# A change to a kernel

A Trainium2 kernel in Tile. Each change is traced through the code before it is run; then its result is given, and at the end why.

## The inputs

From the reference program:

~~~python
D_MODEL = 1024
BATCH = 1
SEQ = 2048
DEPTH = 1
DEC_BATCH = 8
DEC_SEQ = 16
PAST_LEN = 512
CHUNK = 64
M_HEADS = 4
M_HEAD_DIM = 128
M_WIDTH = M_HEADS * M_HEAD_DIM
A_Q_HEADS = 8
A_KV_HEADS = 2
A_HEAD_DIM = 64
A_GROUP = A_Q_HEADS // A_KV_HEADS
A_WIDTH = A_Q_HEADS * A_HEAD_DIM
KV_WIDTH = A_KV_HEADS * A_HEAD_DIM
MIX_WIDTH = M_WIDTH + A_WIDTH
IN_WIDTH = 4 * M_WIDTH + 2 * M_HEADS + A_WIDTH + 2 * KV_WIDTH
WINDOW = 128
WIN_CHUNKS = WINDOW // CHUNK
ROPE_THETA = 10000.0
D_FF = 2816
UP_WIDTH = 2 * D_FF
CONV_W = 3
LN_EPS = 1e-5
DEEPNORM_ALPHA = (2 * DEPTH) ** 0.25
DEEPNORM_BETA = (8 * DEPTH) ** -0.25
kernel_name = 'hybrid_mlstm_swa_convffn_stream_step'
_drawn_inputs = setup_inputs
def setup_inputs(seed: int = 0) -> dict:
    key = jax.random.key(seed)
    ks = jax.random.split(key, 24)
    def nrm(k, shape, scale):
        return jax.random.normal(k, shape, jnp.float32) * scale
    return {
        'x_prompt': nrm(ks[0], (BATCH, SEQ, D_MODEL), 1.0),
        'x_sample': nrm(ks[1], (DEC_BATCH, DEC_SEQ, D_MODEL), 1.0),
        'state_mlstm_C': nrm(ks[2], (DEPTH, DEC_BATCH, M_HEADS, M_HEAD_DIM, M_HEAD_DIM), 0.3),
        'state_mlstm_n': nrm(ks[3], (DEPTH, DEC_BATCH, M_HEADS, M_HEAD_DIM), 0.3),
        'state_mlstm_m': nrm(ks[4], (DEPTH, DEC_BATCH, M_HEADS), 1.0),
        'cache_swa_k': nrm(ks[5], (DEPTH, DEC_BATCH, WINDOW, A_KV_HEADS, A_HEAD_DIM), 1.0),
        'cache_swa_v': nrm(ks[6], (DEPTH, DEC_BATCH, WINDOW, A_KV_HEADS, A_HEAD_DIM), 1.0),
        'state_conv': nrm(ks[7], (DEPTH, DEC_BATCH, CONV_W - 1, UP_WIDTH), 1.0),
        'w_in': nrm(ks[8], (DEPTH, D_MODEL, IN_WIDTH), D_MODEL ** -0.5),
        'b_igate': nrm(ks[9], (DEPTH, M_HEADS), 0.1),
        'b_fgate': jnp.linspace(3.0, 6.0, M_HEADS, dtype=jnp.float32)[None, :] + nrm(ks[10], (DEPTH, M_HEADS), 0.1),
        'g_mlstm_norm': 1.0 + nrm(ks[11], (DEPTH, M_WIDTH), 0.02),
        'attn_sinks': nrm(ks[12], (DEPTH, A_Q_HEADS), 0.5),
        'w_out': nrm(ks[13], (DEPTH, MIX_WIDTH, D_MODEL), MIX_WIDTH ** -0.5 * DEEPNORM_BETA),
        'ln1_g': 1.0 + nrm(ks[14], (DEPTH, D_MODEL), 0.02),
        'ln1_b': nrm(ks[15], (DEPTH, D_MODEL), 0.02),
        'w_up': nrm(ks[16], (DEPTH, D_MODEL, UP_WIDTH), D_MODEL ** -0.5),
        'w_conv': nrm(ks[17], (DEPTH, CONV_W, UP_WIDTH), CONV_W ** -0.5),
        'b_conv': nrm(ks[18], (DEPTH, UP_WIDTH), 0.02),
        'w_down': nrm(ks[19], (DEPTH, D_FF, D_MODEL), D_FF ** -0.5 * DEEPNORM_BETA),
        'ln2_g': 1.0 + nrm(ks[20], (DEPTH, D_MODEL), 0.02),
        'ln2_b': nrm(ks[21], (DEPTH, D_MODEL), 0.02),
    }
def setup_inputs(seed=0):
    import zlib
    import numpy as np
    out = dict(_drawn_inputs(seed))
    spreads = {}
    factors = {'g_mlstm_norm': 21.665,
     'attn_sinks': 200.0,
     'ln1_g': 2.758,
     'ln1_b': 2.75,
     'b_conv': 6.948,
     'ln2_g': 25.864,
     'ln2_b': 24.016,
     'cache_swa_k': 6.852,
     'cache_swa_v': 5.457}
    for name, (base, spread) in spreads.items():
        noise = np.random.default_rng([zlib.crc32(name.encode()), seed]).standard_normal(out[name].shape)
        drawn = base * np.exp(spread * noise) if base else spread * noise
        out[name] = __import__('jax').numpy.asarray(drawn.astype(out[name].dtype))
    for name, factor in factors.items():
        out[name] = (out[name] * factor).astype(out[name].dtype)
    return out
~~~

## The kernel

This version passes the check below. Parts that the changes do not touch are left out, as marked.

~~~python
from contextlib import ExitStack, nullcontext
import numpy as np
import concourse.bass as bass
import concourse.tile as tile
from concourse import mybir
F32 = mybir.dt.float32
F32R = mybir.dt.float32r
AF = mybir.ActivationFunctionType
ALU = mybir.AluOpType
AX = mybir.AxisListType
P = 128
D = 1024
KD = D // P
SEQ = 2048
DB = 8
# ... lines 16 to 19 left out
MH = 4
# ... lines 21 to 24 left out
ALPHA = 2.0 ** 0.25
KSCALE = float(np.float32(128.0 ** -0.5))
# ... lines 27 to 30 left out
WB = 4
# ... lines 32 to 35 left out
HT = 2 * P
# ... lines 37 to 43 left out
DUNITS = [range(k, min(k + 2, NK2)) for k in range(0, NK2, 2)]
def _consts():
# ... lines 46 to 55 left out
    half = 32
    inv = (np.float32(10000.0) ** (-np.arange(half, dtype=np.float32) / np.float32(half))).astype(np.float32)
# ... lines 58 to 60 left out
    c["rope"] = rp.reshape(NT, P, 3, half).transpose(1, 0, 2, 3)
# ... lines 62 to 71 left out
def _layout(i):
# ... lines 73 to 76 left out
    a["xq"] = x[:SEQ].reshape(4, 2, HT, 2, 4, P).transpose(0, 3, 1, 5, 4, 2)
# ... lines 78 to 80 left out
    qk = [np.concatenate([w[:, c:c + HT], w[:, 512 + c:512 + c + HT]], 1) for c in (0, HT)]
    wi = np.stack([*qk, qa, w[:, 1536:2048], w[:, 1024:1536]], 0)
    a["wi"] = wi.reshape(NG, 2, 4, P, 2, HT).transpose(0, 4, 1, 3, 2, 5)
# ... lines 84 to 113 left out
def _results(r):
    C = np.ascontiguousarray
    y = r["y"].reshape(TOK, D)
    cp, cs = r["cn_p"], r["cn_s"]
    return (
        C(y[:SEQ].reshape(1, SEQ, D)), C(y[SEQ:].reshape(DB, DS, D)),
        C(cp[:, :, :128].transpose(1, 0, 2)[None, None]), C(cp[:, :, 128].T[None, None]),
        C(r["m_p"].reshape(1, 1, MH)),
        C(r["kv_p"][:, :128].reshape(1, 1, P, 2, 64)), C(r["kv_p"][:, 128:].reshape(1, 1, P, 2, 64)),
        C(r["conv_p"].transpose(2, 1, 0).reshape(1, 1, 2, 2 * FF)),
        C(cs[:, :, :, :128].transpose(2, 1, 0, 3)[None]), C(cs[:, :, :, 128].transpose(2, 1, 0)[None]),
        C(r["m_s"].T[None]),
        C(r["kv_s"][:, :128].reshape(1, DB, DS, 2, 64)), C(r["kv_s"][:, 128:].reshape(1, DB, DS, 2, 64)),
        C(r["conv_s"].transpose(2, 3, 1, 0).reshape(1, DB, 2, 2 * FF)),
# ... lines 128 to 162 left out
class Prog:
    def __init__(self, tc, a):
        self.tc, self.nc, self.a = tc, tc.nc, a
    def pool(self, name, bufs=1, space=None, **kw):
# ... lines 167 to 171 left out
    def split(self, hi, lo, src):
        nc = self.nc
        nc.scalar.copy(hi, src)
        nc.vector.tensor_sub(lo, src, hi.bitcast(F32))
    def mm3(self, out, ah, al, bh, bl, start, stop):
        mm = self.nc.tensor.matmul
        mm(out, ah, bh, start=start, stop=False)
        mm(out, ah, bl, start=False, stop=False)
        mm(out, al, bh, start=False, stop=stop)
    def run(self):
        PS = bass.MemoryType.PSUM
        nb = len(OBLOCKS)
        with ExitStack() as es:
# ... lines 185 to 188 left out
            self.cp = es.enter_context(self.pool("const"))
            self.dp = es.enter_context(self.pool("dram", space=bass.MemoryType.DRAM))
            es.enter_context(self.tc.manual_schedule(engines={mybir.EngineType.PE}))
            self.setup()
            self.wp = es.enter_context(self.pool("wsb"))
            self.dps = es.enter_context(self.pool("dps", 3, PS))
# ... lines 195 to 223 left out
            for i, _ in enumerate(dense):
                if i >= 8:
                    next(first, None)
                if i == 21:
                    self.f_tokens(0, 1, "t1", "t3", 7, "t2", 6)
# ... lines 229 to 249 left out
    def setup(self):
# ... lines 251 to 258 left out
        self.zws = [[dp.tile([1 if g < KEPT else 2, P, 4, HT], F32, name=f"zws{g}_{i}") for i in range(4)] for g in range(NG)]
# ... lines 260 to 269 left out
    def warm_up(self):
        z = self.wp.tile([P, 512], F32R, name="zero", tag="wlo", bufs=WB)
        raw = self.wp.tile([P, 512], F32, name="zraw", tag="wraw", bufs=4)
# ... lines 273 to 279 left out
    def i_begin(self):
# ... lines 281 to 307 left out
        for i in it:
            if i[0] == "p":
                uq.append(i)
# ... lines 311 to 315 left out
        self.us = self.ur = 0
# ... lines 317 to 324 left out
        self.raws.append([None, False])
    def release(self, n):
        self.halves[1] += n
    def half(self, shape):
        n = self.halves[0]
        self.halves[0] += 1
        if self.extra is not None:
            e = (n - self.extra) % (2 * WB + 2)
            if e < 2:
                return self.wx.tile(shape, F32R, name="w", tag="wex", bufs=2)
        self.turn = 1 - self.turn
        return self.wp.tile(shape, F32R, name="w", tag=("wlo", "whi")[self.turn], bufs=WB)
# ... lines 337 to 339 left out
    def raw_slot(self, shape):
        e = [self.wp.tile(shape, F32, name="wraw", tag="wraw", bufs=4), False]
        self.raws.append(e)
# ... lines 343 to 351 left out
    def next_raw(self):
# ... lines 353 to 363 left out
        if u[0] == "p":
            _, b, g, s = u
            quad = {1: (0, 0), 2: (0, 1), 7: (1, 0), 6: (1, 1), 4: (1, 1)}
            if b == 0:
# ... lines 368 to 373 left out
                if (g, s) == (1, 1):
                    e = self.raw_of[g, quad[s]] = [self.tp.tile([P, 4, HT], F32, name="wraw", tag="qk", bufs=2), False]
# ... lines 376 to 379 left out
                else:
                    e = self.raw_slot([P, 4, HT])
# ... lines 382 to 385 left out
            else:
                self.raw_of[u] = e = self.raw_slot([P, 4, HT])
# ... lines 388 to 400 left out
    def next_split(self):
        V = self.nc.vector
        if self.us >= self.ur:
            return False
        u = self.uq[self.us]
# ... lines 406 to 408 left out
        self.us += 1
        if u[0] == "g":
            e = self.raw_of.pop(u)
            w = self.half([P, 2, 2, 288])[:, :, :, :264]
# ... lines 413 to 417 left out
        hi, lo = [self.half([P, 1152 if at else 1024])[:, at:at + 1024] for _ in range(2)]
# ... lines 419 to 430 left out
    def split_first(self, g, s, hi, lo):
        nc, V = self.nc, self.nc.vector
# ... lines 433 to 451 left out
        if n > 1:
# ... lines 453 to 456 left out
            for h, l, src, k in ((xh, xl, x, 0), (xh, xl, x, 1), (hv, lv, fv, 0), (hv, lv, fv, 1),
                                 (hv, lv, fv, 2), (xh, xl, x, 2), (hv, lv, fv, 3), (xh, xl, x, 3)):
                with self.tc.issue_after(after) if after else nullcontext():
                    after = nc.scalar.copy(h[:, k], src[:, k]).ins
# ... lines 461 to 474 left out
    def x_slot(self, s):
        return [self.xp.tile([P, 4, HT], F32R, name=n, tag=f"{n}{s}", bufs=1) for n in ("oh", "ol")]
    def x_raw(self, q):
        return self.xp.tile([P, 4, HT], F32, name="xr", tag=f"xr{q}", bufs=1)
# ... lines 479 to 482 left out
    def x_steps(self, b, *steps):
        nc, V = self.nc, self.nc.vector
        r = lambda q: self.xr[b, q]
        for s in steps:
            if s == "t3":
                self.spare = False
                self.xt = e = self.raw_slot([P, 4, HT]) if b else [self.tp.tile([P, 4, HT], F32, name="xt", tag="qk", bufs=2), False]
                V.tensor_sub(e[0], r(4), r(2))
            elif s == "t2":
                V.tensor_add(self.xt[0], self.xt[0], r(1))
            elif s == "t4":
                V.tensor_sub(r(4), r(3), self.xt[0])
                self.xt[1] = True
            elif s == "t1":
                V.tensor_sub(r(2), r(2), r(1))
            else:
                x = self.xt[0] if s in (7, 6) else r({1: 1, 2: 3, 3: 4, "b12": 2, 5: 2, 4: 4}[s])
                self.hx[b, s] = h, l = self.x_slot(4 if s == "b12" else s)
                nc.scalar.copy(h, x)
                V.tensor_sub(l, x, h.bitcast(F32))
    def x_single(self, *steps):
        nc, V = self.nc, self.nc.vector
        raw = self.single_raw
        for i in steps:
# ... lines 507 to 510 left out
            nc.scalar.copy(t[:, 0], src)
            V.tensor_sub(t[:, 1], src, t[:, 0].bitcast(F32))
        self.hs[5] = self.hs[1]
    def i_first_weights(self):
        for q in ((0, 0), (1, 0), (1, 1), (0, 1)):
            self.raw_of[0, q] = self.raw_slot([P, 4, HT])
    def i_dense(self):
# ... lines 518 to 525 left out
        for k in (slice(0, 2), slice(2, 4)):
# ... lines 527 to 549 left out
        begin = {("p", 0, 0, 1): ["b12"], ("p", 0, 0, 2): [3], ("p", 0, 1, 1): ["t3", 7],
                 ("t", 0, 0, -1): ["t2", 6], ("t", 0, 2, -1): ["t1", 5, "t4"]}
        self.sb, self.trans = {}, None
        passages = [{1: ["load"], 7: ["t3", 7], 6: ["t2", 6], 3: [3, "t4"], 4: ["b12", "t1"]},
                    {1: ["load"], 6: ["t3"], 7: [7, "t2"], 5: [6], 3: [3, "t4"], 4: ["b12", "t1"]}]
        sums = 0
        after = None
        for item in self.items:
# ... lines 558 to 600 left out
            behind = self.i_after(b, g, s)
# ... lines 602 to 619 left out
            with self.tc.issue_after(behind) if behind and b == 0 else nullcontext():
# ... lines 621 to 632 left out
    def i_product(self, b, g, s):
        mm = self.nc.tensor.matmul
        ps = self.ib[{1: 0, 2: 0, 6: 1, 5: 1, 3: 1, 7: 2, 4: 2}[s]]
# ... lines 636 to 638 left out
        for c, k0 in pairs:
            m = slice(c * P, c * P + P)
            o = ps[:, c * HT:(c + 1) * HT]
            for k in (k0, k0 + 1):
                for i, (w, x) in enumerate(((wh, hh), (wh, hl), (wl, hh))):
                    l, r = (w[:, k, m], x[:, k]) if g < 2 else (x[:, k, m], w[:, k])
                    mm(o, l, r, start=s in (1, 7) and c == k == i == 0, stop=k == 3 and i == 2, skip_group_check=True)
            yield 645
        if b == 0 and s in (1, 2, 5, 4):
            if s == 1:
                self.sb[g] = self.bank([P, 512], "psx")
            o = self.sb[g][:, :HT] if s in (1, 2) else self.sb[g][:, HT:]
            xh, xl = self.hs[s][:, 0], self.hs[s][:, 1]
            for k in range(4):
                for i, (w, x) in enumerate(((wh, xh), (wh, xl), (wl, xh))):
                    mm(o, x[:, k], w[:, k], start=s == 1 and k == i == 0, stop=s in (2, 4) and k == 3 and i == 2, skip_group_check=True)
                if k % 2:
                    yield 645
    def i_direct(self, b, ti, e, ps):
        mm = self.nc.tensor.matmul
        for k in range(KD):
# ... lines 660 to 662 left out
            else:
                s = slice(ti % 2 * P, ti % 2 * P + P)
                xh, xl = [t[:, k % 4, s] for t in self.hx[b, (1, 2, "b12", 3)[ti // 2 * 2 + k // 4]]]
            o = ps[:, :264]
            for i, (x, w) in enumerate(((xh, wh), (xh, wl), (xl, wh))):
                mm(o, x, w, start=k == i == 0, stop=k == KD - 1 and i == 2, skip_group_check=True)
            if k % 2:
                yield 645
    def i_keys(self, b, ti, ps):
# ... lines 672 to 674 left out
        nc.scalar.copy(kv, ps[:, 8:264])
        nc.scalar.copy(self.gates[b][:, ti, :], ps[:, :8])
        self.rope(kv[:, :P], t, 1, nc.vector)
        nc.sync.dma_start(self.zkv[t], kv)
    def i_store(self, b, g, i, j, ev):
        nc = self.nc
        v = ev.rearrange("p (c m) -> p c m", c=2)
        if g < 2:
            f = 4 * i + 2 * g
            nc.sync.dma_start(self.zqk[b][f:f + 2, :, j * HT:(j + 1) * HT].rearrange("f p m -> p f m"), v)
        else:
            z = (self.zqa, self.zog, self.zv)[g - 2]
            for c in range(2):
                nc.sync.dma_start(z[IBLOCKS[b][2 * j + c]][:, i * HT:(i + 1) * HT], v[:, c])
    def i_out(self, b, g, i, j, src):
# ... lines 690 to 694 left out
        elif not i:
            nc.scalar.copy(ev, src)
# ... lines 697 to 699 left out
    def i_after(self, b, g, s):
        nc, V = self.nc, self.nc.vector
        A, B, C = self.ib
        copy = lambda d, x: nc.scalar.activation(d, x, AF.Copy, scale=KSCALE) if g < 2 else nc.scalar.copy(d, x)
        def add(u):
            if g < 2:
                V.scalar_tensor_tensor(u, C, KSCALE, u, op0=ALU.mult, op1=ALU.add)
            else:
                V.tensor_add(u, C, u)
        if s == 1 and g == 0:
            return nc.scalar.copy(B, A).ins
        elif s == 6:
            self.u2 = self.zev()
            copy(self.u2, B)
        elif s == 2:
            self.i_out(b, g, 0, 0, A)
        elif s == 5:
            u4 = self.zev()
            copy(u4, B)
            add(u4)
            self.i_out(b, g, 1, 1, u4)
        elif s == 4:
            add(self.u2)
            self.i_out(b, g, 1, 0, self.u2)
            if b == 0:
                self.i_batch(g)
        elif s == 3:
            self.i_out(b, g, 0, 1, B)
            if g + 1 < NG:
                nc.scalar.copy(B, A)
    def i_batch(self, g):
        nc = self.nc
        ps = self.sb.pop(g)
        t = NPT
        ev = self.zev()
        if g == 2:
            nc.scalar.copy(ev, ps)
# ... lines 737 to 739 left out
        if g < 2:
            nc.scalar.copy(ev[:, :HT], ps[:, :HT])
            nc.scalar.activation(ev[:, HT:], ps[:, HT:], AF.Copy, scale=KSCALE)
# ... lines 743 to 747 left out
        else:
            nc.scalar.copy(ev, ps)
        nc.sync.dma_start((self.zog, self.zv)[g - 3][t], ev)
    def i_transposes(self):
# ... lines 752 to 754 left out
        ps = self.bank([P, 4, P], "pxt")
# ... lines 756 to 758 left out
        nc.scalar.copy(out, ps.rearrange("p a b -> p (a b)"))
        z = self.zqk[0][:, :, 4 * P:]
        for i in range(2):
            nc.sync.dma_start(z[4 * i + 2 * g:4 * i + 2 * g + 2].rearrange("f p m -> p f m"),
                              out[:, i * HT:(i + 1) * HT].rearrange("p (f m) -> p f m", f=2))
    def d_sums(self, k, step):
        nc, V = self.nc, self.nc.vector
# ... lines 766 to 771 left out
        if step == 1:
            l, r = slice(0, 512), slice(512, D)
# ... lines 774 to 780 left out
    def rope(self, A, t, nt, adder):
        V = self.nc.vector
        n = A.shape[-1]
        B = self.mp.tile([P, 512], F32, name="rb", tag="rb", bufs=1)[:, :n]
        r, i0 = self.angles[t]
        cos, ms, sin = [r[:, i0:i0 + nt, i:i + 1, :] for i in range(3)]
        w = A.rearrange("p (t x d) -> p t x d", t=nt, d=32)
        h = lambda z, s: z.rearrange("p (t h s d) -> p t h s d", t=nt, s=2, d=32)[:, :, :, s]
        over = lambda z: z.to_broadcast([P, nt, n // (64 * nt), 32])
        V.tensor_mul(h(B, 0), h(A, 1), over(ms))
        V.tensor_mul(h(B, 1), h(A, 0), over(sin))
        V.tensor_mul(w, w, cos.to_broadcast([P, nt, n // (32 * nt), 32]))
        adder.tensor_add(A, A, B)
# ... lines 794 to 800 left out
    def x_pair(self, b, p):
# ... lines 802 to 811 left out
        nc.scalar.copy(h, raw)
        (nc.gpsimd if b < nb - 1 and p % 2 else nc.vector).tensor_sub(l, raw, h.bitcast(F32))
        self.xs.setdefault(b, []).extend((h[:, i], l[:, i]) for i in range(2))
    def group(self, b, tiles, u0, last):
# ... lines 816 to 820 left out
        for r in rounds:
            ps = {i: self.dps.tile([P, 512], F32, name="dps", tag="dps") for i in r}
            for k in range(KD):
# ... lines 824 to 826 left out
                for i in r:
                    s = slice(i * P, i * P + P)
# ... lines 829 to 837 left out
    def bank(self, shape, name):
        self.chains.ask(HOLDS.get(name, 3500))
        return self.tps.tile(shape, F32, name=name, tag="tb")
    def t_setup(self):
        nc, a, tp = self.nc, self.a, self.tp
        def ld(n):
            t = self.one("k_" + n, list(a[n].shape))
# ... lines 845 to 869 left out
        self.C = self.work("C", [P, MH, 129], bufs=2)
        nc.vector.memset(self.C, 0.0)
# ... lines 872 to 877 left out
    def gate_logs(self, b):
# ... lines 879 to 886 left out
        V = nc.vector
        V.scalar_tensor_tensor(e, x, -1.0, x, op0=ALU.mult, op1=ALU.min)
# ... lines 889 to 894 left out
        for c in (15.0, 13.0, 11.0, 9.0, 7.0, 5.0, 3.0):
            V.scalar_tensor_tensor(p, p, 1.0 / c, s2, op0=ALU.add, op1=ALU.mult)
        V.scalar_tensor_tensor(p, p, 1.0, s, op0=ALU.add, op1=ALU.mult)
        V.tensor_scalar_min(x, x, 0.0)
        V.scalar_tensor_tensor(x, p, -2.0, x, op0=ALU.mult, op1=ALU.add)
# ... lines 900 to 903 left out
        ps = self.bank([MH, 2, P], "pgr")
# ... lines 905 to 911 left out
    def y_row(self, i, b, M):
        self.nc.vector.scalar_tensor_tensor(self.ay[i][32:36], b, -1.0, M, op0=ALU.mult, op1=ALU.subtract)
    def m_cols(self, i, mp=None):
        nc = self.nc
        ps = self.bank([P, 40], "pcol")
# ... lines 917 to 934 left out
    def m_chain(self):
# ... lines 936 to 958 left out
        nc.sync.dma_start(self.a["cn_p"], self.C)
    def m_rows(self, t, b, ti):
        V = self.nc.vector
# ... lines 962 to 964 left out
        V.tensor_tensor_scan(bc, lf, self.seg[:, 0], 0.0, op0=ALU.add, op1=ALU.add)
        V.tensor_sub(a_, li, bc)
        V.tensor_tensor_scan(M, self.seg[:, 0], a_, self.mc, op0=ALU.add, op1=ALU.max)
# ... lines 968 to 987 left out
    def m_masked(self, pm, mask):
        dt = self.work("dt", [P, MH, P])
        self.nc.vector.tensor_tensor(dt, pm, mask.rearrange("p (o m) -> p o m", o=1).to_broadcast([P, MH, P]), op=ALU.add)
# ... lines 991 to 1000 left out
        ps = self.bank([P, MH, P], "pscore")
# ... lines 1002 to 1009 left out
        ps = self.bank([P, MH, P], "pkt")
# ... lines 1011 to 1013 left out
    def m_norm(self, num, emt, og):
        nc = self.nc
        V = nc.vector
        s4 = lambda n: self.work(n, [P, MH], bufs=2)
        st = self.work("bst", [P, MH, 6], bufs=2)
        mv = self.work("bmv", [P, MH, 2], bufs=2)
        r, q, s = s4("mr"), s4("mq"), s4("ms")
        for h in range(MH):
            V.bn_stats(st[:, h], num[h // 2][:, h % 2, :P])
            V.bn_aggr(mv[:, h], st[:, h])
# ... lines 1024 to 1026 left out
        for h in range(MH):
            V.scalar_tensor_tensor(hn[:, h], num[h // 2][:, h % 2, :P], mv[:, h, 0:1], og[:, h], op0=ALU.subtract, op1=ALU.mult)
# ... lines 1029 to 1045 left out
        ps = self.bank([P, MH, P], "pht")
# ... lines 1047 to 1052 left out
    def m_tile(self, t, load, i, mp):
        nc = self.nc
        V = nc.vector
# ... lines 1056 to 1064 left out
        ps = self.m_scores(qk)
# ... lines 1066 to 1072 left out
        for j in range(2):
            ps = self.bank([P, 2, 129], "pnum")
            for i in range(2):
                h = 2 * j + i
                nc.tensor.matmul(ps[:, i], sd[:, h], v1[:, h], start=True, stop=False)
                nc.tensor.matmul(ps[:, i], qk[:, h], self.C[:, h], start=False, stop=True)
            num.append(ps)
        Cn = self.work("C", [P, MH, 129], bufs=2)
        for j in range(2):
# ... lines 1082 to 1085 left out
            for i in range(2):
                h = 2 * j + i
                V.scalar_tensor_tensor(Cn[:, h], self.C[:, h], wi[:, h, P - 1:P], ps[:, i], op0=ALU.mult, op1=ALU.add)
        self.C = Cn
# ... lines 1090 to 1130 left out
    def swa(self, t):
        nc = self.nc
        V = nc.vector
# ... lines 1134 to 1139 left out
        if t == 0:
            slots, nk = [0], 1
            mask = self.mswa[:, :P]
            sel = slice(0, 1)
        else:
            slots, nk = sorted([(t - 1) % RING, r]), 2
            mask = self.mswa[:, P:] if slots[1] == r else self.mswa[:, :2 * P]
            sel = slice(slots[0], slots[1] + 1, slots[1] - slots[0])
        N = nk * P
        mix = self.work("mixa", [P, 4, P])
        def scores(j0):
            sink = [x.rearrange("p (k j) -> p k j", k=2)[:, :, j0:j0 + 2] for x in (self.sink, self.nsink)]
            sc = self.work("sc", [P, 4, 2 * P], bufs=2)
            mx, es, sm = [self.work(n, [P, 4], bufs=2) for n in ("amx", "aes", "asm")]
            ps = [self.bank([P, 2, 2, P], "psc") for _ in range(2)]
            for j in range(2):
                for i, (q, k) in enumerate(((qh, self.kh), (qh, self.kl), (ql, self.kh))):
                    for kvh in range(2):
                        rs = slice(64 * kvh, 64 * kvh + 64)
                        nc.tensor.matmul(ps[kvh][:, j, :nk], q[rs, j0 + j], k[rs, sel], start=i == 0, stop=i == 2)
            for kvh in range(2):
                for j in range(2):
                    c = 2 * kvh + j
                    V.tensor_tensor_reduce(out=sc[:, c, :N], in0=ps[kvh][:, j, :nk].rearrange("p a b -> p (a b)"), in1=mask, scale=1.0, scalar=-3e38,
                                           op0=ALU.add, op1=ALU.max, accum_out=mx[:, c:c + 1])
            w = lambda x: x.rearrange("p (k j) -> p k j", k=2)
            V.scalar_tensor_tensor(w(mx), w(mx), -0.125, sink[1], op0=ALU.mult, op1=ALU.min)
            V.tensor_add(w(es), sink[0], w(mx))
            return sc, mx, es, sm
        def exps(sc, mx, es, sm):
            nc.scalar.activation(es, es, AF.Exp)
            for j in range(4):
                nc.scalar.activation(sc[:, j, :N], sc[:, j, :N], AF.Exp, bias=mx[:, j:j + 1], scale=0.125, accum_out=sm[:, j:j + 1])
        def divided(sc, mx, es, sm):
            V.tensor_add(sm, sm, es)
# ... lines 1175 to 1180 left out
        z.append(scores(2))
# ... lines 1182 to 1191 left out
        for kt in range(nk + 1):
            new = self.work("pth", [P, 2, 512], bufs=2) if kt < nk else None
            for kvh in range(2) if kt < nk else ():
# ... lines 1195 to 1197 left out
                nc.scalar.copy(new[:, kvh], pp)
# ... lines 1199 to 1208 left out
        nc.scalar.copy(mix.rearrange("p a b -> p (a b)"), po)
        self.mix_out(t, 4, mix)
    def t_sample(self):
        nc, a = self.nc, self.a
        V = nc.vector
# ... lines 1214 to 1223 left out
        V.tensor_tensor_scan(bc, self.seg[:, 1], lf, 0.0, op0=ALU.mult, op1=ALU.add)
# ... lines 1225 to 1227 left out
        V.tensor_tensor_scan(M, self.seg[:, 2], ar, 0.0, op0=ALU.add, op1=ALU.max)
# ... lines 1229 to 1265 left out
        def weighted(h):
            vws = []
            for tag, b0 in zip((("qh", "ql", "qa"), ("mixa", "v1", "hn"))[h % 2], (0, 3, 6)):
# ... lines 1269 to 1271 left out
                vws.append((vw, b0, nb))
            return vws
        vws = weighted(0)
        for j in range(2):
            ps = self.bank([P, 2, 129], "pnum")
            for i in range(2):
                h = 2 * j + i
                cn = states[h]
                if h + 2 < MH:
                    states.append(state(h + 2))
# ... lines 1282 to 1285 left out
                for bb in (0, 2, 4, 6, 1, 3, 5, 7):
                    rows = slice(bb // 2 * 32, bb // 2 * 32 + 32)
# ... lines 1288 to 1297 left out
            num.append(ps)
# ... lines 1299 to 1307 left out
    def swa_cache(self, half):
        nc, a = self.nc, self.a
        HB = DB // 2
        bs = slice(half * HB, half * HB + HB)
# ... lines 1312 to 1316 left out
    def swa_sample(self, load, kvc):
        nc, a = self.nc, self.a
        V = nc.vector
# ... lines 1320 to 1329 left out
        HB = DB // 2
        sk = self.sinkx.to_broadcast([P, HB])
        for half in range(2):
            bs = slice(half * HB, half * HB + HB)
            kc, vc = kvc
            vn = self.work("pth", [DS, HB, P], bufs=2, name="vn")
            nc.sync.dma_start(vn, self.zkv[t][half * 64:half * 64 + 64, P:].rearrange("(b l) e -> l b e", b=HB))
            sc = self.work("sc", [P, HB, NK], bufs=2, name="scs")
            mx, es, sm = [self.work(n, [P, HB], bufs=2) for n in ("amx", "aes", "asm")]
            for b0 in (0, 2):
                ps = self.bank([P, 2, NK], "pscs")
                for i in range(2):
                    b = half * HB + b0 + i
                    for kvh in range(2):
                        rs = slice(64 * kvh, 64 * kvh + 64)
# ... lines 1345 to 1348 left out
            V.scalar_tensor_tensor(mx, mx, 0.125, sk, op0=ALU.mult, op1=ALU.max)
            V.tensor_sub(es, sk, mx)
            nc.scalar.activation(es, es, AF.Exp)
# ... lines 1352 to 1354 left out
            V.tensor_add(sm, sm, es)
            V.reciprocal(sm, sm)
            nc.gpsimd.tensor_mul(sc, sc, sm.rearrange("p (b o) -> p b o", o=1).to_broadcast([P, HB, NK]))
            if half:
                self.a_load = self.swa_dma(0)
            yield 2700, 6500
            pts = self.work("pth", [P, 2, HB, P], bufs=2, name="pts")
            pp = self.bank([P, HB, P], "ppt")
            pp2 = self.bank([DS, HB, P], "ppt2")
            for i in range(HB):
                nc.tensor.transpose(pp[:, i], sc[:, i, :P], self.ident)
                nc.tensor.transpose(pp2[:, i], sc[:, i, P:], self.ident)
            nc.scalar.copy(pts[:, 0], pp)
            nc.scalar.copy(pts[:DS, 1], pp2)
            yield 860, 2500
            po = self.bank([P, HB, 64], "ppo")
            halves = [slice(64 * kvh, 64 * kvh + 64) for kvh in range(2)]
            for b in range(HB):
                for cs in halves:
                    nc.tensor.matmul(po[cs, b], vc[:, b, cs], pts[:, 0, b, cs], start=True, stop=False)
                for cs in halves:
                    nc.tensor.matmul(po[cs, b], vn[:, b, cs], pts[:DS, 1, b, cs], start=False, stop=True)
            nc.scalar.copy(mix.rearrange("p j (b l) -> p j b l", b=DB)[:, :, bs], po.rearrange("p b (j l) -> p j b l", j=4))
            if half == 0:
                kvc = self.swa_cache(1)
            yield 1900, 500 if half else 7000
        self.mix_out(t, 4, mix)
    def norm_last(self, y, g, bb, dst, st):
        nc, V = self.nc, self.nc.vector
        mv, s = self.stats(y, st)
        for c in (slice(0, 512), slice(512, 1024)):
            V.scalar_tensor_tensor(y[:, c], y[:, c], mv[:, 0:1], g[:, c], op0=ALU.subtract, op1=ALU.mult)
        for c in (slice(0, 512), slice(512, 1024)):
            V.scalar_tensor_tensor(y[:, c], y[:, c], s[:, 0:1], bb[:, c], op0=ALU.mult, op1=ALU.add)
            nc.sync.dma_start(dst[:, c], y[:, c])
    def stats(self, y, st=None):
        nc = self.nc
        V = nc.vector
        half = st is not None
        if not half:
# ... lines 1395 to 1401 stand in the diff
        nc.gpsimd.tensor_tensor(s[:, 0:1], s[:, 1:2], self.mhalf[:, 0:1], op=ALU.pow)
        return mv, s
    def norm(self, y, g, bb, z):
        V = self.nc.vector
        st = self.wp.tile([P, 2, 6], F32, name="lst", tag="lst", bufs=2)
        V.bn_stats(st[:, 0], y[:, :512])
        yield
        mv, s = self.stats(y, st)
        yield
        V.scalar_tensor_tensor(y, y, mv[:, 0:1], g, op0=ALU.subtract, op1=ALU.mult)
        yield
        V.scalar_tensor_tensor(y, y, s[:, 0:1], bb, op0=ALU.mult, op1=ALU.add)
        self.nc.sync.dma_start(z, y)
    def norm_steps(self, y, g, bb, out):
        nc = self.nc
        V, S = nc.vector, nc.scalar
        one = lambda n, w: self.f2.tile([P, w], F32, name=n, tag=n, bufs=3)
        s = one("nst", 4)
        junk = lambda: self.f2.tile([P, D], F32, name="junk", tag="junk", bufs=1)
        yield
        S.activation(junk(), y, AF.Copy, accum_out=s[:, 0:1])
        yield
        V.tensor_scalar_mul(s[:, 1:2], s[:, 0:1], -1.0 / D)
        yield
        S.activation(junk(), y, AF.Square, bias=s[:, 1:2], accum_out=s[:, 2:3])
        yield
        V.tensor_scalar(s[:, 2:3], s[:, 2:3], 1.0 / D, EPS, op0=ALU.mult, op1=ALU.add)
        nc.gpsimd.tensor_tensor(s[:, 3:4], s[:, 2:3], self.mhalf[:, 0:1], op=ALU.pow)
        yield
        V.scalar_tensor_tensor(y, y, s[:, 1:2], g, op0=ALU.add, op1=ALU.mult)
        yield
        V.scalar_tensor_tensor(y, y, s[:, 3:4], bb, op0=ALU.mult, op1=ALU.add)
        nc.sync.dma_start(out, y)
    def o_setup(self):
        self.ln1, self.norms, self.ynext = [], [], []
        for n in ("ln1_g", "ln1_b"):
            t = self.mp.tile([P, D], F32, name="o_" + n, tag="o_" + n)
            self.nc.sync.dma_start(t, self.a[n].to_broadcast([P, D]))
            self.ln1.append(t)
# ... lines 1441 to 1445 left out
    def o_block(self, b):
        nc, nb = self.nc, len(OBLOCKS)
        tiles = OBLOCKS[b]
        ys = self.ynext + [self.o_x(t) for t in tiles[len(self.ynext):]]
        self.ynext = []
        outs = [self.fp.tile([P, D], F32, name="ymix", tag="hst", bufs=2) for _ in tiles] if b == nb - 1 else ys
        for hf in range(2):
            c = slice(hf * 512, hf * 512 + 512)
            steps = 0
            for cost, ti, ps in self.group(b, tiles, 8 * b + 4 * hf, hf == 1):
# ... lines 1456 to 1467 left out
                nc.vector.scalar_tensor_tensor(y[:, c], ys[ti][:, c], ALPHA, ps, op0=ALU.mult, op1=ALU.add)
                if hf and b < nb - 1:
                    self.norms.append(self.norm(y, *self.ln1, self.zh[tiles[ti]]))
# ... lines 1471 to 1477 left out
    def o_late(self):
        nc, V = self.nc, self.nc.vector
        st = []
        for y, t in self.late:
            st.append(self.stats(y))
            yield
        for hf in range(2):
            c = slice(hf * 512, hf * 512 + 512)
# ... lines 1486 to 1490 left out
            for (y, t), (mv, s) in zip(self.late, st):
                V.scalar_tensor_tensor(y[:, c], y[:, c], mv[:, 0:1], gb[:, 0], op0=ALU.subtract, op1=ALU.mult)
                V.scalar_tensor_tensor(y[:, c], y[:, c], s[:, 0:1], gb[:, 1], op0=ALU.mult, op1=ALU.add)
# ... lines 1494 to 1511 left out
    def f_hT(self, b):
# ... lines 1513 to 1525 left out
        for ti in range(len(tiles)):
            for i in range(2):
# ... lines 1528 to 1530 left out
                nc.scalar.copy(R[:, 4 * i:4 * i + 4, ti * P:(ti + 1) * P], ps)
# ... lines 1532 to 1534 left out
    def f_tokens(self, b, *steps):
        V = self.nc.vector
        R, W = self.hraw[b], len(FBLOCKS[b]) * P
        h = W // 2
        r1, r2, r3, r4 = R[:, :4, :h], R[:, :4, h:W], R[:, 4:, :h], R[:, 4:, h:W]
        src = {1: r1, 7: r2, 6: r2, 2: r3, 5: r1, 3: r4, 4: r3}
        for s in steps:
            if s == "t1":
                V.tensor_sub(r1, r2, r1)
            elif s == "t3":
                V.tensor_sub(r2, r4, r2)
            elif s == "t2":
                V.tensor_sub(r2, r4, r1)
            elif s == "t4":
                V.tensor_sub(r3, r3, r2)
            else:
                pool = self.fp if s in (1, 7, 6) else self.f3 if s == 4 else self.f2
                hi = pool.tile([P, 4, 384], F32R, name=f"hh{s}", tag=f"hh{s}", bufs=1)
                lo = pool.tile([P, 4, 384], F32R, name=f"hl{s}", tag=f"hl{s}", bufs=1)
                self.split(hi[:, :, :h], lo[:, :, :h], src[s])
                self.hc[b, s] = hi[:, :, :h], lo[:, :, :h]
    def f_slot(self, dt=F32R):
        self.slot = (self.slot + 1) % 10
        if self.slot < 8:
            return self.wp.tile([P, KD, P], dt, name="uw", tag=("whi", "wlo")[self.slot % 2], bufs=WB)
        return self.wx.tile([P, KD, P], dt, name="uw", tag="wex", bufs=2)
    def f_raw(self, b, j):
        nc = self.nc
        v, g = [self.wp.tile([P, KD, P], F32, name=n, tag="wraw", bufs=4) for n in ("wv", "wg")]
# ... lines 1564 to 1570 left out
        nc, V = self.nc, self.nc.vector
# ... lines 1572 to 1597 left out
            self.split(w[:, 0], w[:, 1], q)
            if i is not None:
                nc.sync.dma_start(keep, w.bitcast(F32))
        self.wc[b, j, s] = w[:, 0], w[:, 1]
        return True
    def f_ups(self, n):
        nc = self.nc
        for _ in range(AHEAD - n):
            self.f_next()
        self.banks = [[pool.tile([P, 512], F32, name=n, tag=n) for _ in range(3)] for pool, n in ((self.fup, "fup"), (self.dps, "dps"))]
        self.f_written(0)
        self.f_tokens(0, 2)
        late = self.o_late()
        nb = len(FBLOCKS)
        nxt = None
        for i, (b, j, s) in enumerate(self.seq):
            if s == 6 and j == 6 and b + 1 < nb:
                nxt = self.f_hT(b + 1)
            if i == 4:
                self.f_written(1)
            if (b, j, s) == (nb - 2, NFF // 2, 6):
                hist = self.f3.tile([P, 2, 2, NFF, DB, 2], F32, name="hist", tag="hist", bufs=1)
                self.sconv, self.convs = hist[:, 0], hist[:, 1]
                nc.sync.dma_start(self.sconv, self.a["sconv"].rearrange("p (v j) b r -> p v j b r", v=2))
            self.f_product(b, j, s)
            while self.made < min(i + 1 + (AHEAD if b == 0 else AHEAD + 2), len(self.seq)):
                self.f_next()
            self.f_after(b, j, s)
            if i < 4:
                self.f_tokens(0, *((5,), (3,), ("t4",), (4,))[i])
            if j >= 2 and s in (6, 5):
                next(late, None)
            if nxt and s in (6, 5):
                next(nxt, None)
            if b + 1 < nb and j == NFF - 1:
                if s == 1:
# ... lines 1634 to 1648 stand in the diff
    def f_product(self, b, j, s):
        h = len(FBLOCKS[b]) * P // 2
        ps = self.banks[j % 2][{1: 0, 2: 0, 6: 1, 5: 1, 3: 1, 7: 2, 4: 2}[s]][:, :h]
        wh, wl = self.wc.pop((b, j, s))
        hh, hl = self.hc[b, s]
        mm = self.nc.tensor.matmul
        for k in range(4):
            for i, (l, r) in enumerate(((wh, hh), (wh, hl), (wl, hh))):
                mm(ps, l[:, k], r[:, k], start=s in (1, 7) and k == 0 and i == 0, stop=k == 3 and i == 2, skip_group_check=True)
    def f_after(self, b, j, s):
        nc, f2 = self.nc, self.f2
        V, S = nc.vector, nc.scalar
        W = len(FBLOCKS[b]) * P
        h = W // 2
        has_s = NPT in FBLOCKS[b]
# ... lines 1664 to 1671 stand in the diff
        if s == 6:
            u = f2.tile([P, 2, 770], F32, name="u", tag="u", bufs=2)
            self.u = u, *[f2.tile([P, 384], F32, name=m, tag=m, bufs=k)[:, :h] for m, k in (("u2", 2), ("u4", 2))]
            nc.gpsimd.tensor_copy(u[:, :, 0:2], self.prev[:, :, j])
            if has_s:
                nc.gpsimd.tensor_copy(u[:, :, 2 + WP:2 + n].rearrange("p v (b l) -> p v b l", b=DB)[:, :, :, 0:2], self.sconv[:, :, j])
        u, u2, u4 = self.u
        us = u[:, :, 2 + WP:2 + n].rearrange("p v (b l) -> p v b l", b=DB) if has_s else None
# ... lines 1680 to 1700 stand in the diff
            S.activation(c[:, v], u[:, v, 2:2 + n], AF.Identity, bias=w[3], scale=w[2])
            for i in (1, 0):
                V.scalar_tensor_tensor(c[:, v], u[:, v, i:i + n], w[i], c[:, v], op0=ALU.mult, op1=ALU.add)
        nc.gpsimd.tensor_copy(self.prev[:, :, j], u[:, :, WP:WP + 2])
        if has_s:
            nc.gpsimd.tensor_copy(self.convs[:, :, j], us[:, :, :, DS:])
        if b == 0:
            nc.sync.dma_start(self.zc[j], c)
            return
        self.f_gate(c, b, j, WP, n)
        i = (b - 1) * NFF + j
        i = i - 2 if 2 <= i < 20 else i - 6 if 24 <= i < 28 else None
        if b and i is not None:
            W0 = len(FBLOCKS[0]) * P
            c = self.f3.tile([P, 2, 768], F32, name="cc", tag="cc", bufs=2)[:, :, :W0]
            nc.sync.dma_start(c, self.zc[i])
            self.f_gate(c, 0, i, W0, W0)
    def f_gate(self, c, b, j, WP, n):
        nc, V = self.nc, self.nc.vector
        W = len(FBLOCKS[b]) * P
        th = self.f3.tile([P, 768], F32, name="th", tag="th", bufs=2)[:, :n]
        nc.scalar.activation(th, c[:, 1], AF.Tanh, scale=0.5)
        V.scalar_tensor_tensor(th, th, 1.0, c[:, 1], op0=ALU.add, op1=ALU.mult)
        V.tensor_mul(th, th, c[:, 0])
        nc.sync.dma_start(self.zf[b][j, :, :WP], th[:, :WP])
        if n > WP:
            nc.sync.dma_start(self.zf[b][j, :, WP:].rearrange("p (b l) -> p b l", b=DB),
                              th[:, WP:].rearrange("p (b l) -> p b l", b=DB)[:, :, 2:])
    def d_begin(self):
        nb = len(FBLOCKS)
        self.dseq = [(b, s, u) for b in range(nb) for s in (DLAST if b == nb - 1 else DORDER) for u in range(len(DUNITS))]
        self.dw, self.df, self.dr, self.in_down = {}, {}, {}, False
        self.nw = self.nt = self.ring = 0
        self.dq = {}
        nu = len(DUNITS)
        for u in range(nu):
            self.d_load(0, 1, u)
            for b in range(nb):
                n = 7 * nu * b + u
                for q, at in ((1, n - 2 * nu + 4), (2, n - nu + 4), (3, n + 4), (4, n + 4)):
                    if b or q > 2:
                        self.dq.setdefault(at, []).append((b, q, u))
# ... lines 1743 to 1745 left out
    def d_load(self, b, q, u):
# ... lines 1747 to 1753 left out
        ks = slice(DUNITS[u][0], DUNITS[u][-1] + 1)
# ... lines 1755 to 1758 left out
    def d_weights(self):
        if self.nw >= len(self.dseq):
            return
        b, s, u = self.dseq[self.nw]
        self.nw += 1
        ks = DUNITS[u]
        m, k0, c0 = {1: (None, 0, 0), 2: (None, NK2, 0), 3: (None, NK2, 512), 5: (0, 0, 0), 7: (0, 0, 512), 4: (1, 0, 0), 6: (1, 0, 512)}[s]
        src = self.a["wdn"] if m is None else self.zt[m]
        src = src[k0 + ks[0]:k0 + ks[-1] + 1, :, c0:c0 + 512].rearrange("k p n -> p k n")
        n = len(ks) * 512
        raw = self.wp.tile([P, 1024], F32, name="wraw", tag="wraw", bufs=4)
        hi, lo = [self.f_slot().rearrange("p a b -> p (a b)") for _ in range(2)]
        v = lambda t: t[:, :n].rearrange("p (a b) -> p a b", b=512)
        self.nc.sync.dma_start(v(raw), src)
        self.split(hi[:, :n], lo[:, :n], raw[:, :n])
        self.dw[b, s, u] = v(hi), v(lo)
    def d_tokens(self):
        if self.nt >= len(self.dseq):
            return
        V = self.nc.vector
        b, s, u = self.dseq[self.nt]
        self.nt += 1
        h, one = self.d_shape(b)
        ks = slice(DUNITS[u][0], DUNITS[u][-1] + 1)
        n = len(DUNITS[u])
        r = {q: self.dr[b, q][:, ks, :h] for q in (1, 2, 3, 4) if (b, q) in self.dr}
        w = self.fp.tile([P, 2, 2, 384], F32R, name="fu", tag=("hh1", "hl1", "hh7", "hl7", "hh6", "hl6")[self.ring % 6], bufs=1)
        self.ring += 1
        if s == 6:
            V.tensor_sub(r[1], r[4], r[1])
        q = {1: 1, 4: 4, 6: 1, 2: 2, 5: 4, 7: 3, 3: 2}[s]
        wide = h + one if s in (1, 2, 3) else h
        self.split(w[:, 0, :n, :wide], w[:, 1, :n, :wide], self.dr[b, q][:, ks, :wide])
        if s == 5 and one:
            self.split(w[:, 0, :n, h:h + one], w[:, 1, :n, h:h + one], self.dr[b, 1][:, ks, h:h + one])
        if s == 4:
            V.tensor_add(r[4], r[3], r[4])
            V.tensor_sub(r[3], r[1], r[3])
        if s == 5:
            V.tensor_sub(r[2], r[2], r[1])
        self.df[b, s, u] = w[:, 0], w[:, 1]
        for l in self.dq.pop(self.nt, ()) if self.in_down else ():
            self.d_load(*l)
    def f_downs(self):
        nc, a, f2 = self.nc, self.a, self.f2
        V, S = nc.vector, nc.scalar
        mm = nc.tensor.matmul
        ln2 = []
        for n in ("ln2_g", "ln2_b"):
            t = self.fp.tile([P, D], F32, name="f_" + n, tag="hst", bufs=2)
            nc.sync.dma_start(t, a[n].to_broadcast([P, D]))
            ln2.append(t)
        self.skew(self.fp, 480)
        self.in_down = True
        for u in range(len(DUNITS)):
            self.d_load(0, 2, u)
        for n in sorted(n for n in self.dq if n <= self.nt):
            for l in self.dq.pop(n):
                self.d_load(*l)
        x = [self.fup.tile([P, 512], F32, name="fht", tag="fht", bufs=2) for _ in range(2)]
        banks = self.banks[0] + self.banks[1] + x
        for bank in x:
            for i in range(4):
                mm(bank[:, i * P:(i + 1) * P], self.ident, self.ident, start=i == 0, stop=i == 3, skip_group_check=True)
        role = {1: (0, 1, 2), 2: (0, 1, 2), 4: (3, 5, 0), 7: (3, 5, 2), 6: (6, 7, 4), 5: (6, 7, 4), 3: (6, 7, 4)}
# ... lines 1824 to 1839 stand in the diff
            ta, tb = (tiles[2 * np_], None) if p == np_ else (tiles[p], tiles[np_ + p])
            if s == 1:
                S.copy(banks[role[6][2 if p == np_ else p]], ps)
# ... lines 1843 to 1849 stand in the diff
                add(tb, 1, ps, True)
            elif s == 7:
                add(tb, 0, ps, False)
                add(tb, 1, ps, False)
                pending.append(finish(tb, b, s))
            elif s == 3:
                add(ta, 1, ps, True)
                pending.append(finish(ta, b, s))
        def add(t, half, ps, first):
            y = ys[t][:, half * 512:half * 512 + 512]
            if first:
                V.scalar_tensor_tensor(y, y, ALPHA, ps, op0=ALU.mult, op1=ALU.add)
            else:
# ... lines 1863 to 1869 stand in the diff
        for g, (b, s, u) in enumerate(self.dseq):
            tiles = FBLOCKS[b]
            h, one = self.d_shape(b)
            np_ = h // P
            ts = [*tiles[:np_], *tiles[2 * np_:]] if s == 1 else tiles[np_:2 * np_] if s == 2 else []
            if 0 <= u - 2 < len(ts):
                t = ts[u - 2]
                ys[t] = f2.tile([P, D], F32, name="yacc", tag="yacc", bufs=6)
                nc.sync.dma_start(ys[t], self.zh[t])
            ops[u] = *self.dw.pop((b, s, u)), *self.df.pop((b, s, u))
            cols = [*range(np_), *([np_] if one and s in (1, 2, 5, 3) else [])]
            last = b == nb - 1 and s == DLAST[-1]
            if not last:
                for p in cols[::-1] if s == 7 else cols:
                    product(s, p, [u])
            elif u == 0:
                cols = cols[::-1]
                for p in cols:
# ... lines 1888 to 1898 stand in the diff
            for f in pending[:2] * (2 if b == nb - 1 and s == DLAST[-1] else 1):
                if next(f, self) is self and f in pending:
                    pending.remove(f)
            while self.nw < min(g + 5, len(self.dseq)):
                self.d_weights()
            while self.nt < min(g + 6, len(self.dseq)):
                self.d_tokens()
def kernel(**inputs):
    import concourse.bacc as bacc
    from concourse.bass_utils import run_bass_kernel_spmd
    arrays = _layout(inputs)
    nc = bacc.Bacc("TRN2", target_bir_lowering=False, num_devices=1, dynamic_dma_scratch_size=2048)
    args = {n: nc.dram_tensor(n, v.shape, F32, kind="ExternalInput").ap() for n, v in arrays.items()}
    for n, s in OUTS.items():
        args[n] = nc.dram_tensor(n, s, F32, kind="ExternalOutput").ap()
    with tile.TileContext(nc) as tc:
        Prog(tc, args).run()
    r = run_bass_kernel_spmd(nc, [arrays], core_ids=[0])
    return _results(r.results[0])
~~~

## The check

Each version is built for the chip and then run in the instruction-level simulator with its race detector on. The run must end, and the outputs must be finite and agree with the reference within bounds. A version can fail by a data race, a semaphore race, a deadlock, NaN or inf, wrong values, a read of memory that it has not written, or a refusal by the build. The simulator fills memory that was never written with NaN and refuses most reads of bytes that still belong to an earlier tile. Tile gives a tile its slot at its first write; tiles of one tag take their slots in the order in which the code first writes them, while other ready work may be reordered; a deadlock over slots is found when the kernel is built. The race detector takes semaphore waits and drains, with what follows from them, as order. Queue order serves between TensorE's matmuls and transposes, except in the row-tile case below; on another engine it does not order a compute instruction's write after an earlier compute instruction's read, whatever the distance. It also counts as data races, when nothing orders them, two engines on one PSUM bank and 32-partition quadrant, reads included; two matmuls from different row tiles of one tiling mode into one bank and quadrant; and two Pool instructions in which different Q7 cores both read or both write the same 16 partitions, the cores being counted from each operand's start partition. A wait on an engine's compute instruction covers its earlier compute instructions. Most reads of SBUF or PSUM bytes last written under another tensor's name are refused, padding included.

## Change 1, to the kernel above

~~~diff
--- before.py
+++ after.py
@@ -1395,7 +1395,7 @@
             st = self.wp.tile([P, 2, 6], F32, name="lst", tag="lst", bufs=2)
         mv = self.wp.tile([P, 2], F32, name="lmv", tag="lmv", bufs=2)
         s = self.wp.tile([P, 2], F32, name="lsc", tag="lsc", bufs=2)
-        for i in range(half, 2):
+        for i in range(half if not half or st.shape[1] == 2 else 2, 2):
             V.bn_stats(st[:, i], y[:, i * 512:(i + 1) * 512])
         V.bn_aggr(mv, st)
         V.tensor_scalar_add(s[:, 1:2], mv[:, 1:2], EPS)
@@ -1634,15 +1634,22 @@
                     for _ in nxt:
                         pass
                     nxt = None
-                self.f_tokens(b + 1, *{1: (1, "t1", "t3"), 7: (7, "t2"), 6: (6,), 2: (2,), 5: (5, "t4"), 3: (3,), 4: (4,)}[s])
+                with self.behind():
+                    self.f_tokens(b + 1, *{1: (1, "t1", "t3"), 7: (7, "t2"), 6: (6,), 2: (2,), 5: (5, "t4"), 3: (3,), 4: (4,)}[s])
             if b == nb - 1 and j == NFF - 3 and s == 6:
                 self.d_begin()
             if b == nb - 1 and j == NFF - 1 and s not in (1, 7):
-                self.d_weights()
-                if s != 4:
-                    self.d_tokens()
+                with self.behind():
+                    self.d_weights()
+                    if s != 4:
+                        self.d_tokens()
         nc.sync.dma_start(self.a["conv_p"], self.prev.rearrange("p v j r -> p (v j) r"))
         nc.sync.dma_start(self.a["conv_s"], self.convs.rearrange("p v j b r -> p (v j) b r"))
+    def behind(self):
+        es = ExitStack()
+        for i in self.gone:
+            es.enter_context(self.tc.issue_after(i.ins))
+        return es
     def f_written(self, i):
         for c in range(4):
             self.nc.tensor.matmul(self.banks[i][1][:, c * P:(c + 1) * P], self.ident, self.ident, start=c == 0, stop=c == 3, skip_group_check=True)
@@ -1664,8 +1671,10 @@
         WP = W - P if has_s else W
         n = WP + (DB * (DS + 2) if has_s else 0)
         A, B, C = [x[:, :h] for x in self.banks[j % 2]]
+        self.gone = []
+        gone = self.gone.append
         if s == 1:
-            S.copy(B, A)
+            gone(S.copy(B, A))
             return
         if s == 7:
             return
@@ -1680,21 +1689,21 @@
         m = WP - h
         dec = lambda z: z[:, m:].rearrange("p (b l) -> p b l", b=DB)
         if s == 6:
-            S.copy(u2, B)
+            gone(S.copy(u2, B))
         elif s == 2:
-            S.copy(u[:, 0, 2:2 + h], A)
+            gone(S.copy(u[:, 0, 2:2 + h], A))
         elif s == 5:
-            S.copy(u4, B)
-            V.tensor_add(u[:, 1, 2 + h:2 + WP], C[:, :m], u4[:, :m])
+            gone(S.copy(u4, B))
+            gone(V.tensor_add(u[:, 1, 2 + h:2 + WP], C[:, :m], u4[:, :m]))
             if has_s:
-                V.tensor_add(us[:, 1, :, 2:], dec(C), dec(u4))
+                gone(V.tensor_add(us[:, 1, :, 2:], dec(C), dec(u4)))
         elif s == 3:
-            S.copy(u[:, 0, 2 + h:2 + WP], B[:, :m])
+            gone(S.copy(u[:, 0, 2 + h:2 + WP], B[:, :m]))
             if has_s:
-                S.copy(us[:, 0, :, 2:], dec(B))
+                gone(S.copy(us[:, 0, :, 2:], dec(B)))
         if s != 4:
             return
-        V.tensor_add(u[:, 1, 2:2 + h], C, u2)
+        gone(V.tensor_add(u[:, 1, 2:2 + h], C, u2))
         c = self.f3.tile([P, 2, 768], F32, name="cc", tag="cc", bufs=2)[:, :, :n]
         for v in range(2):
             w = [self.cw[:, v * NFF + j, i:i + 1] for i in range(4)]
@@ -1824,16 +1833,16 @@
         nb, nu = len(FBLOCKS), len(DUNITS)
         ys, ops = {}, {}
         last_tile = FBLOCKS[-1][0]
-        st = self.wp.tile([P, 2, 6], F32, name="st", tag="st", bufs=1)
-        def product(s, p, units):
-            ps = banks[role[s][2 if p == np_ else p]]
+        st = self.wp.tile([P, 4, 6], F32, name="st", tag="st", bufs=1)
+        def product(s, p, units, q=slice(0, 512)):
+            ps = banks[role[s][2 if p == np_ else p]][:, q]
             c = slice(p * P, p * P + P)
             for u in units:
                 wh, wl, fh, fl = ops[u]
                 n = len(DUNITS[u])
                 for k in range(n):
                     for i, (l, r) in enumerate(((fh, wh), (fh, wl), (fl, wh))):
-                        mm(ps, l[:, k, c], r[:, k], start=s in (1, 4, 7) and u == 0 and k == 0 and i == 0,
+                        mm(ps, l[:, k, c], r[:, k, q], start=s in (1, 4, 7) and u == 0 and k == 0 and i == 0,
                            stop=u == nu - 1 and k == n - 1 and i == 2, skip_group_check=True)
         def after(s, p):
             ps = banks[role[s][2 if p == np_ else p]]
@@ -1843,7 +1852,8 @@
             elif s == 2:
                 add(ta, 0, ps, True)
                 if ta == last_tile:
-                    V.bn_stats(st[:, 0], ys[ta][:, :512])
+                    for i in range(2):
+                        V.bn_stats(st[:, i], ys[ta][:, i * HT:i * HT + HT])
             elif s in (4, 6):
                 add(tb, 0, ps, s == 4)
             elif s == 5 and tb is not None:
@@ -1863,7 +1873,7 @@
                 V.tensor_add(y, y, ps)
         def finish(t, b, step):
             if b == nb - 1 and step == 3:
-                self.norm_last(ys[t], *ln2, a["y"][t], st if t == last_tile else None)
+                self.norm_last(ys[t], *ln2, a["y"][t], None)
                 return
             yield from self.norm_steps(ys[t], *ln2, a["y"][t])
         pending = []
@@ -1888,11 +1898,19 @@
                     product(s, p, [u])
             elif u == nu - 1:
                 cols = cols[::-1]
-                for p in cols:
+                for p in cols[:-1]:
                     product(s, p, range(1, nu))
                     after(s, p)
                     for _ in pending.pop():
                         pass
+                y = ys[last_tile]
+                for i in range(2):
+                    q = slice(i * HT, i * HT + HT)
+                    product(s, cols[-1], range(1, nu), q)
+                    z = y[:, 512:][:, q]
+                    V.scalar_tensor_tensor(z, z, ALPHA, banks[role[s][cols[-1]]][:, q], op0=ALU.mult, op1=ALU.add)
+                    V.bn_stats(st[:, 2 + i], z)
+                self.norm_last(y, *ln2, a["y"][last_tile], st)
             if u == nu - 1 and not last:
                 for p in cols[::-1] if s == 7 else cols:
                     after(s, p)
~~~

### Trace

1. The hunks in order.
 - `stats`: the range of its `bn_stats` loop depends on `st.shape[1]`; tags `lst`, `lmv`, `lsc`.
 - `f_ups`: `f_tokens`, `d_weights` and `d_tokens` are wrapped in `self.behind()`, which nests `issue_after` on the instructions in `self.gone`.
 - `f_after`: the ScalarE and VectorE reads of the banks are collected in `self.gone`.
 - `f_downs`: `st` grows from [P,2,6] to [P,4,6], tag `st`; `product` takes a column slice `q`.
 - `after`, s == 2: two `bn_stats` of 256 columns replace one of 512.
 - `finish`: it always passes None to `norm_last`.
 - Last loop: the last column is done in two 256-column halves of its bank, and `norm_last` is called directly.

2. `range(half if not half or st.shape[1] == 2 else 2, 2)` has three callers' cases. With None, `half` is False, so the range is 0..1 over a fresh `lst` tile. From `norm`, `st` is [P,2,6] and `half` is True, so only i = 1 runs, and `norm` itself wrote `st[:, 0]`. From the last tile, `shape[1]` is 4, so `range(2, 2)` is empty and all four groups must come from outside. Only that third case needs its writers traced, which step 8 does.

3. Is `self.gone` set at every `behind()`? `self.f_after(b, j, s)` runs earlier in the same trip, and `self.gone = []` stands ahead of `if s == 1:`, so no return passes it. At s == 1 the list holds one ACT copy; at s == 7 it is empty and the stack holds nothing; at s == 5 it holds one ACT copy and one or two DVE adds; at s == 4 it holds one DVE add. `.ins` on a returned instruction is what `return nc.scalar.copy(B, A).ins` uses. The ExitStack is filled before the `with`, which enters the stack and closes the contexts at its end. The name is always bound.

4. Can the new edges close a cycle? `issue_after` adds an edge without a semaphore from each instruction traced in the block on that engine to the earlier one. Take b = 0, j = NFF-1, s = 5. `S.copy(u4, B)` waits for the matmuls of this product, whose `self.wc` and `self.hc` operands were traced before it. The add waits for that copy and for bank C. The split of `f_tokens(1, 5, "t4")` then goes behind them; its tag `hh5` has one buffer, and its previous reader is the `f_product` of block 0, s = 5, issued before `f_after`. TensorE is scheduled in code order, and no product up to this trip reads the new `hh5`.
 At s == 4, the add needs C and `u2`, both older. In the last block, `d_tokens` writes tags such as `hh1`, whose readers at j = NFF-1 s = 1 precede. The `d_weights` tiles of `wraw`, `whi` and `wlo` are likewise first written after older users in code order. Every edge points backward in the code, so a cycle would need an older instruction to wait on a newer one; the printed lines contain none.

5. Could the edges remove a wait? They only add order. The copy and add operands in `f_after` are the same slices as before, so the data dependencies stay.

6. `product` with the default `q=slice(0, 512)` gives `banks[..][:, 0:512]` and `r[:, k, 0:512]`, the whole width of `v(hi)`, which is "p a b" with b = 512. Every other call is unchanged. With `q` a half, `r[:, k, q]` is [P,256], `l[:, k, c]` is [P,128] and the output is [P,256], inside one 2 KiB bank.

7. Column and bank of the split part. At u = nu-1, `cols` is recomputed at the top of the trip as 0..np_-1 (perhaps with np_) and then reversed, so `cols[-1]` is 0. For p = 0, `ta` is `tiles[0]`, and `last_tile = FBLOCKS[-1][0]` is that tile. With DLAST ending in 3, as `finish` with `step == 3` implies, `role[3][0]` is 6. `product` picks `role[s][p]`, also 6. The old path ran `add(ta, 1, ps, True)`, i.e. y·ALPHA + ps on columns 512..1023; the new one does it on `y[:, 512:][:, 0:256]` and then on the next 256. Together they cover the half once each, with no second ALPHA factor. The skipped `after(s, 0)` would only have added and appended `finish`, and both are replaced here. Columns in `cols[:-1]` still append and pop their own generator.

8. Who writes `st`? For s == 2, p = 0, after `add(ta, 0, ps, True)`, i = 0 and 1 write `st[:, 0]` and `st[:, 1]` from y columns 0..255 and 256..511. No s == 3 operation touches that half of the tile before `norm_last`. The split loop writes `st[:, 2]` and `st[:, 3]`. All four groups cover 256 columns, so `bn_aggr` weighs them equally and yields the mean and variance of 1024. The s == 2 branch has to precede s == 3, and the old `st[:, 0]` relied on the same. The four groups are written under one tile name before `V.bn_aggr(mv, st)`, in code order, and Tile tracks the dependency on VectorE.

9. Accumulation flags: for s = 3, `start=s in (1, 4, 7) and ...` is False in both halves, so no bits are cleared. Unit 0 was added over the full 512 columns earlier, and each half then adds units 1..nu-1 once. The Trainium skill's PSUM page says a matmul without the first flag adds where the bit is set, and that the last flag has no effect; on a chip the `stop` on half 0 therefore does not disturb half 1, and here every matmul of `product` passes `skip_group_check=True`.

10. Bank conflict: is the DVE read of `banks[6][:, 0:256]` against the matmuls into `[:, 256:512]` unordered? The Trainium skill's PSUM page counts any two engines in one bank and quadrant, disjoint columns included, as a collision. The code order is product half 0, read half 0, product half 1, read half 1. Tile's dependency tracking works by bank: it serializes any same-bank pair of two engines within one tensor, and both slices are of the same tile. So the first matmul of half 1 gets a wait on the first `scalar_tensor_tensor`, and the second read waits for half 1's matmuls. `bn_stats` reads `z` in SBUF, outside the bank. The collision is ordered away, at a cost in time only.

11. Operand life: the second half rereads `ops[u]` for u = 1..nu-1. This is the last step of `dseq`, so `d_weights` and `d_tokens` take no more slots. The data is still there.

12. Legality and space: `z` is SBUF and the bank is the one PSUM input of the instruction, as in `add`. `st` grows by 48 bytes per partition; the total cannot be formed from the printed lines, and the growth is small. `norm_last` contains no yield, so the direct call executes its body.

13. Forecast: nothing found fails. The riskiest access is the DVE read of half 0 beside TensorE writes to half 1 of bank 6, closed by bank-level tracking on the one tile. The remaining doubt is nested `issue_after` and the unprinted DLAST and space figures. A pass is expected.

Verdict before the run: it passes the check (chance of passing: 83 in 100).

### Result

The version passed the check.

## Why change 1 passed

A near version read memory that it had not written, or went out of bounds:

~~~text
RuntimeError: Attempt to read data for sbuf tensor lst_9357 (id: 1189) accessed memory that's partially uninitialized
~~~

From that version to this one:

~~~diff
--- before.py
+++ after.py
@@ -1396,5 +1396,5 @@
         mv = self.wp.tile([P, 2], F32, name="lmv", tag="lmv", bufs=2)
         s = self.wp.tile([P, 2], F32, name="lsc", tag="lsc", bufs=2)
-        for i in range(0 if half else 2):
+        for i in range(half if not half or st.shape[1] == 2 else 2, 2):
             V.bn_stats(st[:, i], y[:, i * 512:(i + 1) * 512])
         V.bn_aggr(mv, st)
~~~

The place where it could most easily have broken is the set of statistics that `V.bn_aggr(mv, st)` reads. `stats` has three kinds of caller: None, where `half` is False and groups 0 and 1 are written; `norm`, whose `lst` tile is [P, 2, 6] and which itself writes only `st[:, 0]`; and the last tile, whose `st` is now [P, 4, 6] with all four groups written outside. The line `for i in range(half if not half or st.shape[1] == 2 else 2, 2):` serves all three: range 0..1, range 1..1, and empty.

The near version's `range(0 if half else 2)` is empty for every caller that passes a tile. For `norm` that leaves `st[:, 1]` unwritten, 24 of 48 bytes per partition, and `bn_aggr` reads the whole tile. The message names `lst_9357`, "partially uninitialized", and `lst` is that tile's name. The rule, a refused read of unwritten memory, comes from the message and the stated check.

The split product's other risk, VectorE reading half 0 of a bank while TensorE writes half 1, is closed by same-bank serialization within one PSUM tile; the PSUM skill page makes such an overlap a collision even on disjoint columns.

On a chip. No chip run of this version is shown, and a pass in the simulator leaves that open.

The trace in hindsight. The forecast was right. Step 2 decided it: it separates the three cases and shows that i = 1 still runs for `norm`; step 8 shows that the four groups of `st` have writers. Step 10 closes the bank risk. Step 7 rests on left-out lines for `DLAST` ("With DLAST ending in 3") and step 12 for the space total; the result settles both doubts, together with the nested `issue_after` doubt of step 13, for the build and the simulator only.

To carry over. When a shared helper's loop range is changed for one caller that now fills a larger statistics tile, run the range for every caller and check that each group the aggregate reads has a writer.
